# A change to a kernel

A Trainium2 kernel in Tile. Each change is traced through the code before it is run; then its result is given, and at the end why.

## The inputs

From the reference program:

~~~python
D_MODEL = 1024
BATCH = 1
SEQ = 512
DEPTH = 2
GRID_W = 64
CTX_LEN = 256
N_EVEN = (DEPTH + 1) // 2
N_ODD = DEPTH // 2
HEAD_DIM_A = 64
E_A = D_MODEL
HEADS_A = E_A // HEAD_DIM_A
E_B = D_MODEL
LORA_W = 64
LORA_A = 64
SHORT_CONV = 3
E_C = 2 * D_MODEL
CONF_CONV = 31
PROJ_EVEN = 4 * E_A + 4 * E_B
EVEN_SPLITS = [E_A, 2 * E_A, 3 * E_A, 4 * E_A, 4 * E_A + E_B, 4 * E_A + 2 * E_B, 4 * E_A + 3 * E_B]
RMS_EPS = 1e-6
LN_EPS = 1e-5
GN_EPS = 64e-5
kernel_name = "hybrid_rwkv7_shortconv_conformer_dit"
_drawn_inputs = setup_inputs
def setup_inputs(seed: int = 0) -> dict:
    key = jax.random.key(seed)
    ks = iter(jax.random.split(key, 40))
    nrm = lambda shape, s: jax.random.normal(next(ks), shape, jnp.float32) * s
    uni = lambda shape, lo, hi: jax.random.uniform(next(ks), shape, jnp.float32, lo, hi)
    D = D_MODEL
    return {
        "x": nrm((BATCH, SEQ, D), 1.0),
        "c": nrm((BATCH, D), 1.0),
        "ctx": nrm((BATCH, CTX_LEN, D), 1.0),
        "c_ctx": nrm((D,), 1.0),
        "mod_w": nrm((DEPTH, D, 3 * D), 0.5 * D ** -0.5),
        "mod_b": nrm((DEPTH, 3 * D), 0.01),
        "g_pre": 1.0 + nrm((DEPTH, D), 0.02),
        "g_post": 1.0 + nrm((DEPTH, D), 0.02),
        "ev_w_in": nrm((N_EVEN, D, PROJ_EVEN), D ** -0.5),
        "ev_w_out": nrm((N_EVEN, E_A + E_B, D), (E_A + E_B) ** -0.5),
        "ev_mu_rkv": uni((N_EVEN, 3, E_A), 0.0, 1.0),
        "ev_mu_wa": uni((N_EVEN, 2, D), 0.0, 1.0),
        "ev_w0": uni((N_EVEN, 2, E_A), -6.0, -0.5),
        "ev_w1": nrm((N_EVEN, 2, D, LORA_W), D ** -0.5),
        "ev_w2": nrm((N_EVEN, 2, LORA_W, E_A), 0.5 * LORA_W ** -0.5),
        "ev_a0": nrm((N_EVEN, 2, E_A), 0.1),
        "ev_a1": nrm((N_EVEN, 2, D, LORA_A), D ** -0.5),
        "ev_a2": nrm((N_EVEN, 2, LORA_A, E_A), 0.5 * LORA_A ** -0.5),
        "ev_k_k": 0.85 + nrm((N_EVEN, E_A), 0.05),
        "ev_k_a": 1.0 + nrm((N_EVEN, E_A), 0.05),
        "ev_r_k": nrm((N_EVEN, 2, HEADS_A, HEAD_DIM_A), 0.1),
        "ev_lnx_w": 1.0 + nrm((N_EVEN, E_A), 0.02),
        "ev_lnx_b": nrm((N_EVEN, E_A), 0.01),
        "ev_sc_w": nrm((N_EVEN, SHORT_CONV, E_B), SHORT_CONV ** -0.5),
        "od_w_in": nrm((N_ODD, D, 3 * E_C), D ** -0.5),
        "od_dw_w": nrm((N_ODD, CONF_CONV, E_C), CONF_CONV ** -0.5),
        "od_dw_b": nrm((N_ODD, E_C), 0.01),
        "od_ln_w": 1.0 + nrm((N_ODD, E_C), 0.02),
        "od_ln_b": nrm((N_ODD, E_C), 0.01),
        "od_w_out": nrm((N_ODD, E_C, D), E_C ** -0.5),
    }
def setup_inputs(seed=0):
    import zlib
    import numpy as np
    out = dict(_drawn_inputs(seed))
    spreads = {}
    factors = {'mod_b': 3.266,
     'g_pre': 3.867,
     'g_post': 6.965,
     'ev_mu_wa': 3.896,
     'ev_w1': 6.425,
     'ev_w2': 6.448,
     'ev_a0': 7.632,
     'ev_k_k': 22.088,
     'ev_k_a': 2.817,
     'ev_lnx_w': 200.0,
     'ev_lnx_b': 200.0,
     'od_dw_b': 8.0,
     'od_ln_w': 133.541,
     'od_ln_b': 200.0,
     'ctx': 3.237,
     'c_ctx': 7.036}
    for name, (base, spread) in spreads.items():
        noise = np.random.default_rng([zlib.crc32(name.encode()), seed]).standard_normal(out[name].shape)
        drawn = base * np.exp(spread * noise) if base else spread * noise
        out[name] = __import__('jax').numpy.asarray(drawn.astype(out[name].dtype))
    for name, factor in factors.items():
        out[name] = (out[name] * factor).astype(out[name].dtype)
    return out
~~~

## The kernel

This version passes the check below. Parts that the changes do not touch are left out, as marked.

~~~python
import math
from contextlib import ExitStack
import concourse.bass as bass
import concourse.tile as tile
from concourse import mybir
from concourse._compat import with_exitstack
F32 = mybir.dt.float32
F32R = mybir.dt.float32r
AF = mybir.ActivationFunctionType
ALU = mybir.AluOpType
PSUM = bass.MemoryType.PSUM
DRAM = bass.MemoryType.DRAM
P = 128
D = 1024
KT = 8
SEQ = 512
CTX = 256
TOK = CTX + SEQ
NPAIR = 8
CH = 64
NCTX = CTX // CH
NLAT = SEQ // CH
# ... lines 23 to 26 left out
KAPPA = math.exp(-0.5)
# ... lines 28 to 36 left out
def kernel_body(ctx: ExitStack, tc: tile.TileContext, I: dict, out: bass.AP):
    nc = tc.nc
    V, S, G, T = nc.vector, nc.scalar, nc.gpsimd, nc.tensor
    def mm(o, lhsT, rhs, start, stop):
        T.matmul(o, lhsT, rhs, start=start, stop=stop)
    def mm3(o, ah, al, bh, bl, start, stop):
        T.matmul(o, ah, bh, start=start, stop=False)
        T.matmul(o, ah, bl, start=False, stop=False)
        T.matmul(o, al, bh, start=False, stop=stop)
    cp = ctx.enter_context(tc.tile_pool(name="cp", bufs=1))
    dp = ctx.enter_context(tc.tile_pool(name="dp", bufs=1, space=DRAM))
    def const(name, shape, dt=F32):
# ... lines 49 to 55 stand in the diff
    epsr = const("epsr", [P, 3])
    G.memset(ones, 1.0)
    G.memset(epsr[:, 0:1], RMS_EPS)
    G.memset(epsr[:, 1:2], LN_EPS)
# ... lines 60 to 66 stand in the diff
        "g_pre0": I["g_pre"][0], "mod_b0": I["mod_b"][0], "c": I["c"][0], "c_ctx": I["c_ctx"],
        "mu_wa": I["ev_mu_wa"][0], "mu_rkv": I["ev_mu_rkv"][0], "w0": I["ev_w0"][0],
        "a0": I["ev_a0"][0], "k_k": I["ev_k_k"][0], "k_a": I["ev_k_a"][0], "r_k": I["ev_r_k"][0],
        "lnx_w": I["ev_lnx_w"][0], "lnx_b": I["ev_lnx_b"][0], "sc_w": I["ev_sc_w"][0],
        "mod_b1": I["mod_b"][1], "g_pre1": I["g_pre"][1], "g_post": I["g_post"],
        "ln_w": I["od_ln_w"][0], "ln_b": I["od_ln_b"][0],
# ... lines 73 to 78 left out
        for nm, n in grp:
            colpos[nm] = (gi, off, n)
            off += n
    def col(nm, j, n=1):
        gi, off, _ = colpos[nm]
        return colt[gi][:, off + j : off + j + n]
    s2 = const("s2", [P, KT, 2])
# ... lines 86 to 88 left out
    modc1 = const("modc1", [P, 24])
    gsc1 = const("gsc1", [P, 8])
    tanhT = const("tanhT", [P, TOK])
    xaT = const("xaT", [P, TOK])
    ysp = dp.tile([16, P, SEQ], F32, tag="ysp", name="ysp")
    w_in = I["ev_w_in"][0]
    with ExitStack() as l0:
        hpool = l0.enter_context(tc.tile_pool(name="hpool", bufs=1))
# ... lines 97 to 108 stand in the diff
            for j in range(2):
                nc.sync.dma_start(tokt[:, j, :], I["ctx"][0, j * P : (j + 1) * P, :])
            for j in range(4):
                nc.sync.dma_start(tokt[:, 2 + j, :], I["x"][0, j * P : (j + 1) * P, :])
            for gi, grp in enumerate((COLS_A, COLS_B, COLS_C)):
                rows = sp.tile([P, P], F32, tag=f"rows{gi}", name=f"rows{gi}")
                n_all = 0
                for nm, n in grp:
                    src = colsrc[nm]
                    while len(src.shape) > 1:
                        src = src.flatten() if False else src.rearrange(
                            "a b -> (a b)" if len(src.shape) == 2 else "a b c -> (a b c)")
                    nc.scalar.dma_start(rows[n_all : n_all + n, :], src.rearrange("(a b) -> a b", b=P))
                    n_all += n
                pt = ps_at(f"rowsT{gi}")
                T.transpose(pt[:, :n_all], rows[:n_all, :], ident[:n_all, :n_all])
# ... lines 125 to 136 stand in the diff
                                   in1=col("g_pre0", 0, 8).unsqueeze(2).to_broadcast([P, 8, 2]),
                                   op0=ALU.add, op1=ALU.mult)
            ss = sp.tile([P, 6], F32, tag="ss", name="ss")
            junk = sp.tile([P, D], F32, tag="junk", name="junk")
            for j in range(6):
                S.activation(junk, tokt[:, j, :], AF.Square, accum_out=ss[:, j : j + 1])
            rs = sp.tile([P, 6], F32, tag="rs", name="rs")
            S.activation(rs, ss, AF.Sqrt, bias=epsr[:, 0:1], scale=1.0 / D)
# ... lines 145 to 157 left out
            for z in range(2):
                nc.scalar.dma_start(w1c[:, :, z, :], I["ev_w1"][0, z].rearrange("(k p) r -> p k r", p=P))
                nc.scalar.dma_start(a1c[:, :, z, :], I["ev_a1"][0, z].rearrange("(k p) r -> p k r", p=P))
            pwl, pal = ps_mm("pwl"), ps_mm("pal")
            pwc = ps_at("pwc")
            for kt in range(KT):
                hp = sp2.tile([P, 772], F32, tag="hp", name=f"hp{kt}")
                for c0 in (0, 257, 771):
                    G.memset(hp[:, c0 : c0 + (2 if c0 == 257 else 1)], 0.0)
                for (z, o0, n, d0) in ((1, 0, CTX, 1), (0, CTX, SEQ, 259)):
# ... lines 168 to 176 stand in the diff
                for (zi, nm, w, pl) in ((0, "w", w1c, pwl), (1, "a", a1c, pal)):
                    xw = sp2.tile([P, 770], F32, tag="xw" + nm, name=f"xw{nm}{kt}")
                    V.scalar_tensor_tensor(out=xw, in0=dh, scalar=col("mu_wa", zi * 8 + kt), in1=hp[:, 1:771],
                                           op0=ALU.mult, op1=ALU.add)
                    lhs = w[:, kt].rearrange("p a b -> p (a b)")
                    mm(pl, lhs, xw[:, 258:770], kt == 0, kt == KT - 1)
                    mm(pwc[:, zi * CTX : (zi + 1) * CTX], lhs, xw[:, 0:CTX], kt == 0 and zi == 0, kt == KT - 1 and zi == 1)
            S.activation(tanhT[:, 0:CTX], pwc[:, 0:CTX], AF.Tanh)
# ... lines 185 to 308 stand in the diff
                    V.tensor_scalar(out=bon, in0=kd, scalar1=col("r_k", p), scalar2=None, op0=ALU.mult)
                elif lat:
# ... lines 311 to 338 stand in the diff
                        pav = pa[:, : 4 * wdt].rearrange("p (c x) -> p c x", x=wdt)
# ... lines 340 to 365 stand in the diff
            G.memset(X.rearrange("p s t -> p (s t)")[:, 0:1024:33], 1.0)
            for i in range(30, 0, -1):
                m = 31 - i
                tv = tmp[:, : i * m].rearrange("p (a b) -> p a b", b=m)
# ... lines 370 to 530 stand in the diff
            return lp.tile(shape, dt, tag=name, name=name)
        gg = big("gg", [P, 2, D])
        h1h = big("h1h", [P, KT, SEQ], F32R)
        h1l = big("h1l", [P, KT, SEQ], F32R)
        x1d = dp.tile([4, P, D], F32, tag="x1d", name="x1d")
        def w2k(name, dt=F32R):
            return lp.tile([P, 512], dt, tag="w2k", name=name, bufs=40)
        def split(src, name):
            raw = lp.tile([P, 512], F32, tag="raw", name=name + "r", bufs=6)
            dst = raw if len(src.shape) == 2 else raw.rearrange("p (k c) -> p k c", c=src.shape[2])
# ... lines 541 to 545 left out
        with ExitStack() as mo:
            mps = mo.enter_context(tc.tile_pool(name="mps", bufs=1, space=PSUM))
            mp1 = mps.tile([P, 32], F32, tag="mp1", name="mp1")
            for kt in range(KT):
                for q in range(4):
                    mw = lp.tile([P, D], F32, tag="xr", name=f"mw1_{kt}{q}", bufs=8)
                    src = I["mod_w"][0, :, 2048:3072] if q == 0 else I["mod_w"][1, :, (q - 1) * D : q * D]
# ... lines 553 to 563 left out
            for j in range(4):
                pg = mps.tile([P, 512], F32, tag="pg", name=f"pgb{j}", bufs=2)
# ... lines 566 to 606 left out
        cps = l1.enter_context(tc.tile_pool(name="cps", bufs=1, space=PSUM))
# ... lines 608 to 697 left out
        for j in range(16):
# ... lines 699 to 701 left out
            for half in range(2):
                wh, wl = split(src[:, 4 * half : 4 * half + 4, :], f"wz{j}{half}")
                for k in range(4):
                    kt = 4 * half + k
# ... lines 706 to 715 left out
        for mp_ in range(2):
            acc = [[pm_(f"f{mp_}{i}{n}") for n in range(2)] for i in range(2)]
            for j in range(16):
                yh, yl = ys[j]
                for n in range(2):
                    wh, wl = split(w2[j * P : (j + 1) * P, n * 512 : n * 512 + 512], f"wf{mp_}{j}{n}")
# ... lines 722 to 730 left out
def _consts():
    import numpy as np
    f = np.float32
    ident = np.eye(P, dtype=f)
    blk = np.zeros((P, P), f)
# ... lines 736 to 740 left out
    for half in range(2):
# ... lines 742 to 748 left out
    scm = np.ones((P, NLAT * 66), f)
# ... lines 750 to 764 left out
        fwd[r + 1], ker[r + 1] = xr, gi - gr
        fwd[r + 2], ker[r + 2] = xi, gr + gi
        inv[:, r] = yr + yi
        inv[:, r + 1] = yi
        inv[:, r + 2] = -yr
# ... lines 770 to 776 stand in the diff
        "ev_mu_wa", "ev_w0", "ev_w1", "ev_w2", "ev_a0", "ev_a1", "ev_a2", "ev_k_k", "ev_k_a", "ev_r_k",
        "ev_lnx_w", "ev_lnx_b", "ev_sc_w", "od_w_in", "od_dw_w", "od_dw_b", "od_ln_w", "od_ln_b", "od_w_out"]
def kernel(**inputs):
    import numpy as _np
    import concourse.bacc as _bacc
# ... lines 782 to 797 left out
~~~

## The check

Each version is built for the chip and then run in the instruction-level simulator with its race detector on. The run must end, and the outputs must be finite and agree with the reference within bounds. A version can fail by a data race, a semaphore race, a deadlock, NaN or inf, wrong values, a read of memory that it has not written, or a refusal by the build. The simulator fills memory that was never written with NaN and refuses most reads of bytes that still belong to an earlier tile. Tile gives a tile its slot at its first write; tiles of one tag take their slots in the order in which the code first writes them, while other ready work may be reordered; a deadlock over slots is found when the kernel is built. The race detector takes semaphore waits and drains, with what follows from them, as order. Queue order serves between TensorE's matmuls and transposes, except in the row-tile case below; on another engine it does not order a compute instruction's write after an earlier compute instruction's read, whatever the distance. It also counts as data races, when nothing orders them, two engines on one PSUM bank and 32-partition quadrant, reads included; two matmuls from different row tiles of one tiling mode into one bank and quadrant; and two Pool instructions in which different Q7 cores both read or both write the same 16 partitions, the cores being counted from each operand's start partition. A wait on an engine's compute instruction covers its earlier compute instructions. Most reads of SBUF or PSUM bytes last written under another tensor's name are refused, padding included.

## Change 1, to the kernel above

~~~diff
--- before.py
+++ after.py
@@ -49,7 +49,7 @@
         return cp.tile(shape, dt, tag=name, name=name)
     ident = const("ident", [P, P])
     blk = const("blk", [P, P])
-    blkm = const("blkm", [P, P])
+    ctr = const("ctr", [P, P])
     maskE = const("maskE", [P, 2, P])
     scm = const("scm", [P, NLAT * 66])
     ones = const("ones", [P, P])
@@ -60,7 +60,7 @@
     G.memset(epsr[:, 2:3], GN_EPS)
     nc.sync.dma_start(ident, I["ident"])
     nc.scalar.dma_start(blk, I["blk"])
-    nc.scalar.dma_start(blkm, I["blkm"])
+    nc.scalar.dma_start(ctr, I["ctr"])
     nc.scalar.dma_start(maskE, I["maskE"])
     nc.scalar.dma_start(scm, I["scm"])
     colsrc = {
@@ -97,12 +97,12 @@
         wp = l0.enter_context(tc.tile_pool(name="wp", bufs=2))
         ps = l0.enter_context(tc.tile_pool(name="ps", bufs=1, space=PSUM))
         def ps_mm(name):
-            return ps.tile([P, 512], F32, tag="mm", name=name, bufs=3)
+            return ps.tile([P, 512], F32, tag="mm", name=name, bufs=2)
         def ps_at(name):
             return ps.tile([P, 512], F32, tag="at", name=name, bufs=2)
-        hh = hpool.tile([P, KT, TOK], F32R, tag="hh", name="hh")
-        hl = hpool.tile([P, KT, TOK], F32R, tag="hl", name="hl")
-        with ExitStack() as st:
+        hlat = tuple(hpool.tile([P, KT, SEQ], F32R, tag=t, name=t) for t in ("hlh", "hll"))
+        def start(hch, hcl):
+            st = ExitStack()
             sp = st.enter_context(tc.tile_pool(name="sp", bufs=1))
             sp2 = st.enter_context(tc.tile_pool(name="sp2", bufs=2))
             tokt = sp.tile([P, 6, D], F32, tag="tokt", name="tokt")
@@ -125,12 +125,14 @@
                 V.tensor_copy(colt[gi], pt[:, :n_all])
             S.activation(s2[:, :, 0], col("c", 0, 8), AF.Silu)
             S.activation(s2[:, :, 1], col("c_ctx", 0, 8), AF.Silu)
-            mp = ps.tile([P, 16, 2], F32, tag="uh", name="mp")
+            mp = ps.tile([P, 16, 2], F32, tag="zo", name="mp", bufs=2)
             for kt in range(KT):
-                mw = sp2.tile([P, 2048], F32, tag="mw", name=f"mw{kt}", bufs=3)
-                nc.gpsimd.dma_start(mw, I["mod_w"][0, kt * P : (kt + 1) * P, 0:2048])
-                for j in range(16):
-                    mm(mp[:, j, :], mw[:, j * P : (j + 1) * P], s2[:, kt, :], kt == 0 and j == 0, kt == KT - 1 and j == 15)
+                for q in range(2):
+                    mw = sp2.tile([P, D], F32, tag="mw", name=f"mw{kt}{q}", bufs=5)
+                    nc.gpsimd.dma_start(mw, I["mod_w"][0, kt * P : (kt + 1) * P, q * D : (q + 1) * D])
+                    for j in range(8):
+                        mm(mp[:, 8 * q + j, :], mw[:, j * P : (j + 1) * P], s2[:, kt, :],
+                           kt == 0 and q == 0 and j == 0, kt == KT - 1 and q == 1 and j == 7)
             V.tensor_tensor(out=modc0, in0=mp, in1=col("mod_b0", 0, 16).unsqueeze(2).to_broadcast([P, 16, 2]),
                             op=ALU.add)
             V.scalar_tensor_tensor(out=gsc0, in0=modc0[:, 8:16, :], scalar=1.0,
@@ -168,9 +170,9 @@
                     V.tensor_scalar(out=hp[:, d0 : d0 + n], in0=xT[:, kt, o0 : o0 + n],
                                     scalar1=gsc0[:, kt, z : z + 1], scalar2=modc0[:, kt, z : z + 1],
                                     op0=ALU.mult, op1=ALU.add)
-                    S.copy(hh[:, kt, o0 : o0 + n], hp[:, d0 : d0 + n])
-                    V.tensor_tensor(out=hl[:, kt, o0 : o0 + n], in0=hp[:, d0 : d0 + n], in1=hh[:, kt, o0 : o0 + n],
-                                    op=ALU.subtract)
+                    dh_, dl_ = (hch, hcl) if z else hlat
+                    S.copy(dh_[:, kt, :], hp[:, d0 : d0 + n])
+                    V.tensor_tensor(out=dl_[:, kt, :], in0=hp[:, d0 : d0 + n], in1=dh_[:, kt, :], op=ALU.subtract)
                 dh = sp2.tile([P, 770], F32, tag="dh", name=f"dh{kt}")
                 G.tensor_tensor(out=dh, in0=hp[:, 0:770], in1=hp[:, 2:772], op=ALU.add)
                 V.scalar_tensor_tensor(out=dh, in0=dh, scalar=0.5, in1=hp[:, 1:771], op0=ALU.mult, op1=ALU.subtract)
@@ -185,124 +187,120 @@
             S.activation(tanhT[:, CTX:], pwl, AF.Tanh)
             S.copy(xaT[:, 0:CTX], pwc[:, CTX : 2 * CTX])
             S.copy(xaT[:, CTX:], pal)
-        wk = l0.enter_context(tc.tile_pool(name="wk", bufs=1))
-        def persist(name, shape):
-            return wk.tile(shape, F32, tag=name, name=name)
-        raw = persist("raw", [P, SEQ + 2])
-        cx = persist("cx", [P, NLAT, 66])
-        sg = persist("sg", [P, NLAT, 66])
-        Nt = persist("Nt", [P, 32, 32])
-        TT = persist("TT", [P, 32, 64])
-        H0 = persist("H0", [P, NPAIR, 2, P])
-        omu = persist("omu", [P, 24])
-        hmu = persist("hmu", [P, 24])
-        oka = persist("oka", [P, 8])
-        G.memset(raw[:, 0:1], 0.0)
+            st.close()
+        cvp = l0.enter_context(tc.tile_pool(name="cvp", bufs=1))
+        cx = cvp.tile([P, NLAT, 66], F32, tag="cx", name="cx")
+        H0 = cvp.tile([P, NPAIR, 2, P], F32, tag="H0", name="H0")
+        omu = cvp.tile([P, 24], F32, tag="omu", name="omu")
+        hmu = cvp.tile([P, 24], F32, tag="hmu", name="hmu")
+        hka = cvp.tile([P, 8], F32, tag="hka", name="hka")
+        oka = cvp.tile([P, 8], F32, tag="oka", name="oka")
+        hcol = cvp.tile([P, 80], F32, tag="hcol", name="hcol")
         G.memset(cx[:, :, 0:66:65], 0.0)
-        G.memset(sg[:, :, 0:66:65], 0.0)
-        G.memset(Nt, 0.0)
-        G.memset(TT, 0.0)
-        uh = ps.tile([P, 512], F32, tag="uh", name="uh", bufs=1)
-        V.memset(uh, 0.0)
-        V.tensor_scalar(out=omu, in0=col("mu_rkv", 0, 24), scalar1=-1.0, scalar2=1.0, op0=ALU.mult, op1=ALU.add)
-        V.tensor_scalar(out=hmu, in0=col("mu_rkv", 0, 24), scalar1=0.5, scalar2=None, op0=ALU.mult)
-        V.tensor_scalar(out=oka, in0=col("k_a", 0, 8), scalar1=-1.0, scalar2=1.0, op0=ALU.mult, op1=ALU.add)
+        uhs = [ps.tile([P, 512], F32, tag=f"uh{i}", name=f"uh{i}") for i in range(2)]
+        for u in uhs:
+            V.memset(u, 0.0)
+        half = {}
+        def hc(nmh, j):
+            return hcol[:, half[nmh] + j : half[nmh] + j + 1]
+        env = {}
         def load_w(cb, name):
-            wr = wp.tile([P, KT, P], F32, tag="wr", name="wr" + name, bufs=2)
-            nc.sync.dma_start(wr, w_in[:, cb * P : (cb + 1) * P].rearrange("(k p) c -> p k c", p=P))
-            wh = wp.tile([P, KT, P], F32R, tag="wh", name="wh" + name)
-            wl = wp.tile([P, KT, P], F32R, tag="wl", name="wl" + name)
-            S.copy(wh, wr)
-            V.tensor_tensor(out=wl, in0=wr, in1=wh, op=ALU.subtract)
-            return wh, wl
-        def proj(w, o, t0, n):
+            hv = []
+            for b in range(2):
+                wr = wp.tile([P, 4, P], F32, tag="wr", name=f"wr{name}{b}", bufs=4)
+                nc.sync.dma_start(wr, w_in[b * 512 : b * 512 + 512, cb * P : (cb + 1) * P].rearrange(
+                    "(k p) c -> p k c", p=P))
+                wh = wp.tile([P, 4, P], F32R, tag="wh", name=f"wh{name}{b}", bufs=3)
+                wl = wp.tile([P, 4, P], F32R, tag="wl", name=f"wl{name}{b}", bufs=3)
+                S.copy(wh, wr)
+                V.tensor_tensor(out=wl, in0=wr, in1=wh, op=ALU.subtract)
+                hv.append((wh, wl))
+            return hv
+        def proj(w, o, h, n):
             for kt in range(KT):
-                mm3(o, w[0][:, kt, :], w[1][:, kt, :], hh[:, kt, t0 : t0 + n], hl[:, kt, t0 : t0 + n],
-                    kt == 0, kt == KT - 1)
-        def tl(tag, name, n=SEQ, bufs=1):
-            return wk.tile([P, SEQ], F32, tag=tag, name=name, bufs=bufs)[:, :n]
+                wh, wl = w[kt // 4]
+                mm3(o, wh[:, kt % 4, :], wl[:, kt % 4, :], h[0][:, kt, :], h[1][:, kt, :], kt == 0, kt == KT - 1)
         def ch3(t):
             return t.rearrange("p (c x) -> p c x", x=CH)
-        def shifted(p, which, nm, t0, n):
+        def tl(tag, name, n, bufs=1):
+            return env["wk"].tile([P, env["n"]], F32, tag=tag, name=name, bufs=bufs)[:, :n]
+        def shifted(p, which, nm, n):
             w = load_w(which * 8 + p, nm)
             pl = ps_mm("p" + nm)[:, :n]
-            proj(w, pl, t0, n)
+            proj(w, pl, env["h"], n)
             j = which * 8 + p
             res = tl("rkv"[which] + "_", nm, n)
-            sh = tl("tmp", "sh" + nm, n, 4)
+            sh = tl("tmp", "sh" + nm, n, 3)
+            raw = env["raw"]
             S.copy(raw[:, 1 : n + 1], pl)
-            G.memset(raw[:, n + 1 : n + 2], 0.0)
             S.activation(res, pl, AF.Copy, scale=omu[:, j : j + 1])
             G.tensor_tensor(out=sh, in0=raw[:, 0:n], in1=raw[:, 2 : n + 2], op=ALU.add)
             V.scalar_tensor_tensor(out=res, in0=sh, scalar=hmu[:, j : j + 1], in1=res, op0=ALU.mult, op1=ALU.add)
             return res
-        def rnorm(src, n, floor, bias, name):
-            c = tl("tmp", "rnc" + name, n, 4)
-            V.transpose(c, src)
-            nb = n // 32
-            q = wk.tile([P, SEQ // 32], F32, tag="rnq", name="rnq" + name, bufs=2)
-            cv = c.rearrange("p (a b) -> p a b", b=32)[:, :, 0]
-            if bias is None:
-                S.activation(q[:, :nb], cv, AF.Sqrt)
-                V.tensor_scalar(out=q[:, :nb], in0=q[:, :nb], scalar1=floor, scalar2=None, op0=ALU.max)
-            else:
-                S.activation(q[:, :nb], cv, AF.Sqrt, bias=bias)
-            V.reciprocal(q[:, :nb], q[:, :nb])
-            r = tl("tmp", "rr" + name, n, 4)
-            V.transpose(r.rearrange("p (a b) -> p a b", b=32), q[:, :nb].unsqueeze(2).to_broadcast([P, nb, 32]))
-            return r
-        def prep(p, lat):
-            st = {"lat": lat}
+        def prep(p, lat, q0):
+            wk = env["wk"]
             t0, n, nch = (CTX, SEQ, NLAT) if lat else (0, CTX, NCTX)
             nm = ("l" if lat else "c") + str(p)
             wdt = P if lat else CH
+            nq = 2 * nch
+            st = {"lat": lat, "nm": nm, "p": p, "nch": nch, "q0": q0}
             lw = wk.tile([P, 2, P], F32, tag="lw", name="lw" + nm, bufs=2)
             for z in range(2):
                 nc.scalar.dma_start(lw[64 * z : 64 * z + 64, 0, :], I["ev_w2"][0, z, :, p * P : (p + 1) * P])
                 nc.scalar.dma_start(lw[64 * z : 64 * z + 64, 1, :], I["ev_a2"][0, z, :, p * P : (p + 1) * P])
-            k_ = shifted(p, 1, "k" + nm, t0, n)
-            v_ = shifted(p, 2, "v" + nm, t0, n)
-            r_ = shifted(p, 0, "r" + nm, t0, n) if lat else None
-            sq = tl("tmp", "sq" + nm, n, 4)
+            k_ = shifted(p, 1, "k" + nm, n)
+            v_ = shifted(p, 2, "v" + nm, n)
+            r_ = shifted(p, 0, "r" + nm, n) if lat else None
+            sq = tl("tmp", "sq" + nm, n, 3)
             S.activation(sq, k_, AF.Square, scale=col("k_k", p))
             pl = ps_at("ss" + nm)[:, :n]
             mm(pl, blk, sq, True, True)
-            rk = rnorm(pl, n, 1e-12, None, "k" + nm)
+            ct = tl("tmp", "rnc" + nm, n, 3)
+            V.transpose(ct, pl)
+            nb = n // 32
+            rq = wk.tile([P, nb], F32, tag="rnq", name="rnq" + nm, bufs=2)
+            S.activation(rq, ct.rearrange("p (a b) -> p a b", b=32)[:, :, 0], AF.Sqrt)
+            V.tensor_scalar(out=rq, in0=rq, scalar1=1e-12, scalar2=None, op0=ALU.max)
+            V.reciprocal(rq, rq)
+            rk = tl("tmp", "rr" + nm, n, 3)
+            V.transpose(rk.rearrange("p (a b) -> p a b", b=32), rq.unsqueeze(2).to_broadcast([P, nb, 32]))
             kk = tl("kk", "kk" + nm, n)
             V.scalar_tensor_tensor(out=kk, in0=k_, scalar=col("k_k", p), in1=rk, op0=ALU.mult, op1=ALU.mult)
-            UV = wk.tile([P, NLAT, P], F32, tag="UV", name="UV" + nm)
+            UV = wk.tile([P, nch, P], F32, tag="UV", name="UV" + nm, bufs=env["nb"])
             for g in range(nch // 4):
                 pv = ps_at(f"pv{nm}{g}")
                 for c in range(4):
-                    mm(pv[64:128, c * P : (c + 1) * P], v_[:, (4 * g + c) * CH : (4 * g + c + 1) * CH], ident, True, True)
+                    mm(pv[64:128, c * P : (c + 1) * P], v_[:, (4 * g + c) * CH : (4 * g + c + 1) * CH], ctr, True, True)
                 S.copy(UV[64:128, 4 * g : 4 * g + 4, :], pv[64:128].rearrange("p (c x) -> p c x", x=P))
-            st["UV"] = UV
-            st["PC"], st["AR"], st["BKt"], st["E"] = [], [], [], {}
-            st["N12"] = wk.tile([P, 2 * NLAT, 32], F32, tag="N12", name="N12" + nm)
+            E = wk.tile([P, 2, nq, wdt], F32, tag="E", name="E" + nm, bufs=env["nb"])
+            st["UV"], st["E"] = UV, E
+            st["PC"], st["AR"], st["BKt"] = [], [], []
             if lat:
-                bon = tl("bon", "bon" + nm)
+                bon = tl("bon", "bon" + nm, n, 2)
             for z in range(2):
                 rows = slice(64 * z, 64 * z + 64)
                 ts = slice(t0, t0 + n)
+                sg = env["sg"]
                 pl = ps_at(f"lw{nm}{z}")[:, :n]
                 mm(pl, lw[rows, 0, :], tanhT[rows, ts], True, True)
-                S.activation(sg[:, :nch, 1:65], ch3(pl), AF.Sigmoid, bias=col("w0", z * 8 + p))
+                S.activation(sg[:, :, 1:65], ch3(pl), AF.Tanh, bias=hc("w0", z * 8 + p), scale=0.5)
+                V.tensor_scalar(out=sg[:, :, 1:65], in0=sg[:, :, 1:65], scalar1=1.0, scalar2=None, op0=ALU.add)
                 pl = ps_at(f"la{nm}{z}")[:, :n]
                 mm(pl, lw[rows, 1, :], xaT[rows, ts], True, True)
-                a = tl(f"a{z}", f"a{nm}{z}", n)
-                S.activation(a, pl, AF.Sigmoid, bias=col("a0", z * 8 + p))
-                cum = wk.tile([P, NLAT, 66], F32, tag="P", name=f"P{nm}{z}")[:, :nch, :]
+                a = tl("a", f"a{nm}{z}", n, 1)
+                S.activation(a, pl, AF.Tanh, bias=hc("a0", z * 8 + p), scale=0.5)
+                cum = wk.tile([P, nch, 66], F32, tag="P", name=f"P{nm}{z}")
                 cumf = cum.rearrange("p c x -> p (c x)")
-                sgf = sg[:, :nch, :].rearrange("p c x -> p (c x)")
+                sgf = sg.rearrange("p c x -> p (c x)")
                 V.tensor_tensor_scan(cumf, scm[:, : nch * 66], sgf if z == 0 else sgf[:, ::-1], 0.0, ALU.mult, ALU.add)
-                iP = ch3(tl("tmp", f"iP{nm}{z}", n, 4))
-                S.activation(iP, cum[:, :, 1:65], AF.Exp, scale=KAPPA)
-                S.activation(cum, cum, AF.Exp, scale=-KAPPA)
-                PC = wk.tile([P, NLAT], F32, tag=f"PC{z}", name=f"PC{nm}{z}", bufs=2)
-                G.tensor_copy(PC[:, :nch], cum[:, :, 64])
+                iP = ch3(tl("tmp", f"iP{nm}{z}", n, 3))
+                S.activation(iP, cum[:, :, 1:65], AF.Exp, scale=0.5 * KAPPA)
+                S.activation(cum, cum, AF.Exp, scale=-0.5 * KAPPA)
+                PC = wk.tile([P, nch], F32, tag=f"PC{z}", name=f"PC{nm}{z}", bufs=2 * env["nb"])
+                G.tensor_copy(PC, cum[:, :, 64])
                 st["PC"].append(PC)
                 kd = tl("kd", f"kd{nm}{z}", n)
-                V.tensor_scalar(out=kd, in0=a, scalar1=col("k_a", p), scalar2=oka[:, p : p + 1],
+                V.tensor_scalar(out=kd, in0=a, scalar1=hka[:, p : p + 1], scalar2=oka[:, p : p + 1],
                                 op0=ALU.mult, op1=ALU.add)
                 V.tensor_tensor(out=kd, in0=kd, in1=k_, op=ALU.mult)
                 if lat and z == 0:
@@ -311,28 +309,25 @@
                     V.scalar_tensor_tensor(out=bon, in0=kd, scalar=col("r_k", 8 + p), in1=bon,
                                            op0=ALU.mult, op1=ALU.add)
                     V.tensor_tensor(out=bon, in0=bon, in1=r_, op=ALU.mult)
-                V.tensor_tensor(out=a, in0=a, in1=kk, op=ALU.mult)
-                AR = wk.tile([P, NLAT, P], F32, tag=f"AR{z}", name=f"AR{nm}{z}")
-                BK = wk.tile([P, NLAT, P], F32, tag="BK", name=f"BK{nm}{z}")
-                kka, ba, kdc = ch3(kk), ch3(a), ch3(kd)
-                Pr = cum
-                iPr = iP
+                V.scalar_tensor_tensor(out=a, in0=a, scalar=1.0, in1=kk, op0=ALU.add, op1=ALU.mult)
+                AR = wk.tile([P, nch, wdt], F32, tag="AR", name=f"AR{nm}{z}", bufs=3 if lat else 8)
+                BK = wk.tile([P, nch, P], F32, tag="BK", name=f"BK{nm}{z}")
+                kka, ba, kdc, Pr, iPr = ch3(kk), ch3(a), ch3(kd), cum, iP
                 if z:
                     Pr, iPr = Pr[:, ::-1, :], iP[:, ::-1, :]
                     kka, ba = kka[:, :, ::-1], ba[:, :, ::-1]
-                V.scalar_tensor_tensor(out=AR[:, :nch, 0:CH], in0=kka, scalar=-1.0, in1=Pr[:, :, 0:CH],
+                V.scalar_tensor_tensor(out=AR[:, :, 0:CH], in0=kka, scalar=-1.0, in1=Pr[:, :, 0:CH],
                                        op0=ALU.mult, op1=ALU.mult)
                 if lat:
                     Pi = Pr[:, :, 1:65]
                     V.tensor_tensor(out=AR[:, :, CH:], in0=ch3(r_), in1=Pi[:, :, ::-1] if z else Pi, op=ALU.mult)
-                V.tensor_tensor(out=BK[:, :nch, 0:CH], in0=ba, in1=iPr, op=ALU.mult)
-                V.tensor_tensor(out=BK[:, :nch, CH:], in0=kdc, in1=iPr[:, :, ::-1] if z else iPr, op=ALU.mult)
+                V.scalar_tensor_tensor(out=BK[:, :, 0:CH], in0=ba, scalar=0.5, in1=iPr, op0=ALU.mult, op1=ALU.mult)
+                V.tensor_tensor(out=BK[:, :, CH:], in0=kdc, in1=iPr[:, :, ::-1] if z else iPr, op=ALU.mult)
                 st["AR"].append(AR)
-                BKt = wk.tile([P, NLAT, P], F32, tag=f"BKt{z}", name=f"BKt{nm}{z}")
+                BKt = wk.tile([P, nch, P], F32, tag="BKt", name=f"BKt{nm}{z}", bufs=3 if lat else 8)
                 st["BKt"].append(BKt)
                 for g in range(nch // 4):
-                    E = wk.tile([P, 2, 4, P], F32, tag=f"E{z}{g}", name=f"E{nm}{z}{g}")
-                    st["E"][z, g] = E
+                    u0 = z * nch + 4 * g
                     for h in range(2):
                         hs = slice(64 * h, 64 * h + 64)
                         pa = ps_at(f"pa{nm}{z}{g}{h}")
@@ -340,26 +335,27 @@
                         for c in range(4):
                             cc = 4 * g + c
                             mm(pav[:, c, :], BK[hs, cc, :], AR[hs, cc, 0:wdt], True, True)
-                        V.tensor_tensor(out=E[:, h, :, 0:wdt], in0=pav,
+                        V.tensor_tensor(out=E[:, h, u0 : u0 + 4, :], in0=pav,
                                         in1=maskE[:, z : z + 1, 0:wdt].to_broadcast([P, 4, wdt]), op=ALU.mult)
-                        q0 = z * nch + 4 * g
-                        for b in range(2):
-                            S.copy(Nt[64 * h + 32 * b : 64 * h + 32 * b + 32, q0 : q0 + 4, :],
-                                   E[32 * b : 32 * b + 32, h, :, 32 * b : 32 * b + 32])
-                        G.tensor_copy(st["N12"][64 * h : 64 * h + 32, q0 : q0 + 4, :], E[0:32, h, :, 32:64])
                 for g in range(nch // 4):
                     pb = ps_at(f"pb{nm}{z}{g}")
                     for c in range(4):
                         T.transpose(pb[:, c * P : (c + 1) * P], BK[:, 4 * g + c, :], ident)
                     S.copy(BKt[:, 4 * g : 4 * g + 4, :], pb.rearrange("p (c x) -> p c x", x=P))
+            Nt = env["Nt"]
+            for h in range(2):
+                for b in range(2):
+                    bs = slice(32 * b, 32 * b + 32)
+                    S.copy(Nt[64 * h + 32 * b : 64 * h + 32 * b + 32, q0 : q0 + nq, :], E[bs, h, :, bs])
             if lat:
                 pb = ps_at("pbon" + nm)
                 mm(pb, blk, bon, True, True)
-                V.tensor_tensor(out=bon, in0=pb, in1=v_, op=ALU.mult)
+                V.scalar_tensor_tensor(out=bon, in0=pb, scalar=0.5, in1=v_, op0=ALU.mult, op1=ALU.mult)
                 st["bv"] = bon
-            solve(nm, nch, st)
             return st
-        def solve(nm, nch, st):
+        def solve(sts):
+            wk, Nt = env["wk"], env["Nt"]
+            nm = sts[0]["nm"]
             X = wk.tile([P, 32, 32], F32, tag="X", name="X" + nm)
             V.transpose(X.rearrange("p s t -> p t s"), Nt.rearrange("p q t -> p t q"))
             tmp = wk.tile([P, 256], F32, tag="xtmp", name="xtmp" + nm)
@@ -370,161 +366,204 @@
                 G.tensor_tensor(out=tv, in0=X[:, :i, i : i + 1].to_broadcast([P, i, m]),
                                 in1=X[:, i : i + 1, i + 1 :].to_broadcast([P, i, m]), op=ALU.mult)
                 G.tensor_tensor(out=X[:, :i, i + 1 :], in0=X[:, :i, i + 1 :], in1=tv, op=ALU.add)
-            V.transpose(TT[:, :, 32:64].rearrange("p q t -> p t q"), X.rearrange("p s t -> p t s"))
-            V.transpose(Nt.rearrange("p q s -> p s q"), X)
-            N12 = st["N12"]
-            nq = 2 * nch
-            for h in range(2):
-                r1 = slice(64 * h, 64 * h + 32)
-                V.tensor_copy(TT[r1, 0:nq, 0:32], TT[r1, 0:nq, 32:64])
-            pg = ps_at("pg" + nm)
-            for h in range(2):
-                r1, r2 = slice(64 * h, 64 * h + 32), slice(64 * h + 32, 64 * h + 64)
-                for q in range(nq):
-                    mm(pg[r2, q * 32 : q * 32 + 32], N12[r1, q, :], Nt[r1, q, :], True, True)
-                S.copy(N12[r2, 0:nq, :], pg[r2, : nq * 32].rearrange("p (c x) -> p c x", x=32))
-            px = ps_at("px" + nm)
-            for h in range(2):
-                r1, r2 = slice(64 * h, 64 * h + 32), slice(64 * h + 32, 64 * h + 64)
-                for q in range(nq):
-                    mm(px[r1, q * 32 : q * 32 + 32], N12[r2, q, :], TT[r2, q, 32:64], True, True)
-                S.copy(TT[r1, 0:nq, 32:64], px[r1, : nq * 32].rearrange("p (c x) -> p c x", x=32))
-            V.tensor_copy(TT[0:64, 16 : 16 + nq, :], TT[64:128, 0:nq, :])
+            R1 = Nt
+            R2 = wk.tile([P, 32, 32], F32, tag="R2", name="R2" + nm)
+            V.transpose(R1.rearrange("p q t -> p t q"), X.rearrange("p s t -> p t s"))
+            V.transpose(R2.rearrange("p q s -> p s q"), X)
+            for st in sts:
+                E, nch, q0, nmp = st["E"], st["nch"], st["q0"], st["nm"]
+                nq = 2 * nch
+                N12 = wk.tile([P, nq, 32], F32, tag="N12", name="N12" + nmp)
+                Gs = N12
+                G.tensor_copy(N12[64:96], E[0:32, 1, :, 32:64])
+                for h in range(2):
+                    for b in range(2):
+                        src = R1[64 * h + 32 * b : 64 * h + 32 * b + 32, q0 : q0 + nq, :]
+                        bs = slice(32 * b, 32 * b + 32)
+                        V.tensor_copy(E[bs, h, :, bs], src)
+                pg = ps_at("pg" + nmp)
+                px = ps_at("px" + nmp)
+                for h in range(2):
+                    r1, r2 = slice(64 * h, 64 * h + 32), slice(64 * h + 32, 64 * h + 64)
+                    for q in range(nq):
+                        lh = N12[64:96, q, :] if h else E[0:32, 0, q, 32:64]
+                        mm(pg[r2, q * 32 : q * 32 + 32], lh, R2[r1, q0 + q, :], True, True)
+                    S.copy(Gs[r2], pg[r2, : nq * 32].rearrange("p (c x) -> p c x", x=32))
+                for h in range(2):
+                    r1, r2 = slice(64 * h, 64 * h + 32), slice(64 * h + 32, 64 * h + 64)
+                    for q in range(nq):
+                        mm(px[r1, q * 32 : q * 32 + 32], Gs[r2, q, :], R1[r2, q0 + q, :], True, True)
+                    S.copy(E[0:32, h, :, 32:64], px[r1, : nq * 32].rearrange("p (c x) -> p c x", x=32))
         def two(t, ca, cb):
             lo, hi = min(ca, cb), max(ca, cb)
             return t[:, lo : hi + 1 : hi - lo, :]
-        def chain(p, st):
-            lat = st["lat"]
-            nch = NLAT if lat else NCTX
-            nm = ("l" if lat else "c") + str(p)
+        def scale_H(st, H, i):
+            t = env["wk"].tile([P, 2, P], F32, tag="HP", name=f"HP{st['nm']}_{i}", bufs=env["nh"])
+            for z in range(2):
+                V.tensor_scalar(out=t[:, z, :], in0=H[:, z, :], scalar1=st["PC"][z][:, i : i + 1], scalar2=None,
+                                op0=ALU.mult)
+            return t
+        def chain_step(st, i):
+            wk = env["wk"]
+            lat, nch, nm, p = st["lat"], st["nch"], st["nm"], st["p"]
             UV, E, BKt, AR, PC = st["UV"], st["E"], st["BKt"], st["AR"], st["PC"]
             W = P if lat else CH
-            if lat:
-                Osb = wk.tile([P, NLAT, P], F32, tag="Osb", name=f"Osb{p}")
-            def scale_H(H, i):
-                t = wk.tile([P, 2, P], F32, tag="HP", name=f"HP{nm}_{i}", bufs=2)
-                for z in range(2):
-                    G.tensor_scalar(out=t[:, z, :], in0=H[:, z, :], scalar1=PC[z][:, i : i + 1], scalar2=None,
-                                    op0=ALU.mult)
-                return t
-            H = H0[:, p] if lat else None
-            HP = scale_H(H, 0) if lat else None
-            for i in range(nch):
-                cs = (i, nch - 1 - i)
-                zo = ps.tile([P, 2, P], F32, tag="zo", name=f"zo{nm}_{i}", bufs=2)
+            uh = uhs[p % 2]
+            if i == 0:
+                st["H"] = H0[:, p] if lat else None
+                st["HP"] = scale_H(st, st["H"], 0) if lat else None
+                if lat:
+                    st["O"] = wk.tile([P, NLAT, P], F32, tag="Osb", name=f"Osb{p}")
+            H, HP = st["H"], st["HP"]
+            cs = (i, nch - 1 - i)
+            zo = ps.tile([P, 2, P], F32, tag="zo", name=f"zo{nm}_{i}", bufs=2)
+            for z in range(2):
+                c = cs[z]
+                if H is not None:
+                    mm(zo[0:W, z, :], AR[z][:, c, 0:W], H[:, z, :], z == 0, False)
+                for h in range(2):
+                    mm(zo[0:64, z, 64 * h : 64 * h + 64], E[64:128, h, z * nch + c, 0:CH],
+                       UV[64:128, c, 64 * h : 64 * h + 64], H is None and z == 0 and h == 0, z == 1 and h == 1)
+            Zs = wk.tile([64, 2, P], F32, tag="Zs", name=f"Zs{nm}_{i}", bufs=2)
+            V.tensor_copy(Zs, zo[0:64])
+            for z in range(2):
+                for h in range(2):
+                    mm(uh[0:64, z * P + 64 * h : z * P + 64 * h + 64], E[0:64, h, z * nch + cs[z], 0:CH],
+                       Zs[:, z, 64 * h : 64 * h + 64], True, True)
+            uv = uh[0:64, 0:256].rearrange("p (z x) -> p z x", x=P)
+            if cs[1] < cs[0]:
+                uv = uv[:, ::-1, :]
+            S.copy(two(UV[0:64], *cs), uv)
+            if not lat or i < nch - 1:
                 for z in range(2):
                     c = cs[z]
-                    if H is not None:
-                        mm(zo[0:W, z, :], AR[z][:, c, 0:W], H[:, z, :], z == 0, False)
                     for h in range(2):
-                        mm(zo[0:64, z, 64 * h : 64 * h + 64], E[z, c // 4][64:128, h, c % 4, 0:CH],
-                           UV[64:128, c, 64 * h : 64 * h + 64], H is None and z == 0 and h == 0, z == 1 and h == 1)
-                Zs = wk.tile([64, 2, P], F32, tag="Zs", name=f"Zs{nm}_{i}", bufs=2)
-                V.tensor_copy(Zs, zo[0:64])
+                        hs = slice(64 * h, 64 * h + 64)
+                        o = 256 + z * P + 64 * h
+                        mm(uh[hs, o : o + 64], BKt[z][:, c, hs], UV[:, c, hs], True, True)
+                if not lat and i == nch - 1:
+                    Hn = H0[:, p]
+                else:
+                    Hn = wk.tile([P, 2, P], F32, tag="H", name=f"H{nm}_{i}", bufs=env["nh"])
                 for z in range(2):
-                    q = z * nch + cs[z]
+                    pc = PC[z][:, i : i + 1]
+                    src = uh[:, 256 + z * P : 256 + (z + 1) * P]
+                    if H is None:
+                        V.tensor_scalar(out=Hn[:, z, :], in0=src, scalar1=pc, scalar2=None, op0=ALU.mult)
+                    else:
+                        V.scalar_tensor_tensor(out=Hn[:, z, :], in0=src, scalar=pc, in1=HP[:, z, :],
+                                               op0=ALU.mult, op1=ALU.add)
+                st["H"] = Hn
+                if i < nch - (2 if lat else 1):
+                    st["HP"] = scale_H(st, Hn, i + 1)
+            if lat:
+                for z in range(2):
+                    c = cs[z]
                     for h in range(2):
-                        mm(uh[0:64, z * P + 64 * h : z * P + 64 * h + 64], TT[0:64, 16 * h + q, :],
-                           Zs[:, z, 64 * h : 64 * h + 64], True, True)
-                uv = uh[0:64, 0:256].rearrange("p (z x) -> p z x", x=P)
+                        hs = slice(64 * h, 64 * h + 64)
+                        mm(zo[64:128, z, hs], E[:, h, z * nch + c, CH:], UV[:, c, hs], False, z == 1 and h == 1)
+                src = zo[64:128]
                 if cs[1] < cs[0]:
-                    uv = uv[:, ::-1, :]
-                S.copy(two(UV[0:64], *cs), uv)
-                if not lat or i < nch - 1:
-                    for z in range(2):
-                        c = cs[z]
-                        for h in range(2):
-                            hs = slice(64 * h, 64 * h + 64)
-                            o = 256 + z * P + 64 * h
-                            mm(uh[hs, o : o + 64], BKt[z][:, c, hs], UV[:, c, hs], True, True)
-                    if not lat and i == nch - 1:
-                        Hn = H0[:, p]
-                    else:
-                        Hn = wk.tile([P, 2, P], F32, tag="H", name=f"H{nm}_{i}", bufs=2)
-                    for z in range(2):
-                        pc = PC[z][:, i : i + 1]
-                        src = uh[:, 256 + z * P : 256 + (z + 1) * P]
-                        if H is None:
-                            V.tensor_scalar(out=Hn[:, z, :], in0=src, scalar1=pc, scalar2=None, op0=ALU.mult)
-                        else:
-                            V.scalar_tensor_tensor(out=Hn[:, z, :], in0=src, scalar=pc, in1=HP[:, z, :],
-                                                   op0=ALU.mult, op1=ALU.add)
-                    H = Hn
-                    if i < nch - (2 if lat else 1):
-                        HP = scale_H(H, i + 1)
-                if lat:
-                    for z in range(2):
-                        c = cs[z]
-                        for h in range(2):
-                            hs = slice(64 * h, 64 * h + 64)
-                            mm(zo[64:128, z, hs], E[z, c // 4][:, h, c % 4, CH:], UV[:, c, hs], False, z == 1 and h == 1)
-                    src = zo[64:128]
-                    if cs[1] < cs[0]:
-                        src = src[:, ::-1, :]
-                    dst = two(Osb[64:128], *cs)
-                    if i < nch // 2:
-                        V.tensor_copy(dst, src)
-                    else:
-                        V.tensor_tensor(out=dst, in0=src, in1=dst, op=ALU.add)
-            if lat:
-                finish(p, st, Osb)
+                    src = src[:, ::-1, :]
+                dst = two(st["O"][64:128], *cs)
+                if i < nch // 2:
+                    S.copy(dst, src)
+                else:
+                    V.tensor_tensor(out=dst, in0=src, in1=dst, op=ALU.add)
         def gate(p, cb, nm):
             w = load_w(cb + p, f"{nm}{p}")
             pz = ps_mm(f"p{nm}{p}")
-            proj(w, pz, CTX, SEQ)
-            g = tl("gz" + nm, f"g{nm}{p}")
-            S.activation(g, pz, AF.Sigmoid)
-            V.tensor_tensor(out=g, in0=pz, in1=g, op=ALU.mult)
+            proj(w, pz, hlat, SEQ)
+            g = cvp.tile([P, SEQ], F32, tag="gz", name=f"g{nm}{p}", bufs=2)
+            S.activation(g, pz, AF.Tanh, scale=0.5)
+            V.scalar_tensor_tensor(out=g, in0=g, scalar=1.0, in1=pz, op0=ALU.add, op1=ALU.mult)
             return g
-        def finish(p, st, Osb):
-            gz = gate(p, 24, "za")
+        def finish(st):
+            wk, p, Osb = env["wk"], st["p"], st["O"]
+            O3 = Osb[64:128].rearrange("p c (h x) -> p (c h) x", x=CH)
+            sq = wk.tile([P, NLAT * 2, CH], F32, tag="X", name=f"osq{p}")
+            S.activation(sq[64:128], O3, AF.Square)
+            rq = wk.tile([P, 16], F32, tag="orq", name=f"orq{p}")
+            V.tensor_reduce(rq[64:128], sq[64:128], mybir.AxisListType.X, ALU.add)
+            S.activation(rq[64:128], rq[64:128], AF.Sqrt, bias=epsr[64:128, 2:3], scale=1.0 / CH)
+            V.reciprocal(rq[64:128], rq[64:128])
+            V.tensor_tensor(out=O3, in0=O3, in1=rq[64:128].unsqueeze(2).to_broadcast([64, 16, CH]), op=ALU.mult)
             po = ps_at(f"po{p}")
             for c in range(NLAT):
                 T.transpose(po[:, c * CH : (c + 1) * CH], Osb[64:128, c, :], ident[64:128, 64:128])
-            oT = tl("oT", f"oT{p}")
-            S.copy(oT, po)
-            pm = ps_at(f"pm{p}")
-            mm(pm, blkm, oT, True, True)
-            V.tensor_tensor(out=oT, in0=oT, in1=pm, op=ALU.subtract)
-            sq = tl("tmp", f"osq{p}", SEQ, 4)
-            S.activation(sq, oT, AF.Square)
-            pv = ps_at(f"pvar{p}")
-            mm(pv, blkm, sq, True, True)
-            rs = rnorm(pv, SEQ, None, epsr[:, 2:3], f"o{p}")
-            V.tensor_tensor(out=oT, in0=oT, in1=rs, op=ALU.mult)
-            V.scalar_tensor_tensor(out=oT, in0=oT, scalar=col("lnx_w", p), in1=st["bv"], op0=ALU.mult, op1=ALU.add)
-            V.scalar_tensor_tensor(out=oT, in0=oT, scalar=col("lnx_b", p), in1=gz, op0=ALU.add, op1=ALU.mult)
+            gz = gate(p, 24, "za")
+            oT = tl("tmp", f"oT{p}", SEQ, 3)
+            V.scalar_tensor_tensor(out=oT, in0=po, scalar=hc("lnx_w", p), in1=st["bv"], op0=ALU.mult, op1=ALU.add)
+            V.scalar_tensor_tensor(out=oT, in0=oT, scalar=hc("lnx_b", p), in1=gz, op0=ALU.add, op1=ALU.mult)
             nc.sync.dma_start(ysp[p], oT)
         def conv_branch(p):
             w = load_w(40 + p, f"cg{p}")
             pcg = ps_mm(f"pcg{p}")
-            proj(w, pcg, CTX, SEQ)
-            cg = tl("cg", f"cg{p}")
+            proj(w, pcg, hlat, SEQ)
+            cg = cvp.tile([P, SEQ], F32, tag="cg", name=f"cg{p}")
             S.copy(cg, pcg)
             w = load_w(48 + p, f"xb{p}")
             pxb = ps_mm(f"pxb{p}")
-            proj(w, pxb, CTX, SEQ)
+            proj(w, pxb, hlat, SEQ)
             V.tensor_tensor(out=cx[:, :, 1:65], in0=ch3(pxb), in1=ch3(cg), op=ALU.mult)
-            yb = tl("yb", f"yb{p}")
-            V.tensor_scalar(out=ch3(yb), in0=cx[:, :, 0:64], scalar1=col("sc_w", p), scalar2=None, op0=ALU.mult)
+            yb = cvp.tile([P, SEQ], F32, tag="yb", name=f"yb{p}")
+            V.tensor_scalar(out=ch3(yb), in0=cx[:, :, 0:64], scalar1=hc("sc_w", p), scalar2=None, op0=ALU.mult)
             for j in (1, 2):
-                V.scalar_tensor_tensor(out=ch3(yb), in0=cx[:, :, j : j + 64], scalar=col("sc_w", 8 * j + p),
+                V.scalar_tensor_tensor(out=ch3(yb), in0=cx[:, :, j : j + 64], scalar=hc("sc_w", 8 * j + p),
                                        in1=ch3(yb), op0=ALU.mult, op1=ALU.add)
             w = load_w(32 + p, f"bg{p}")
             pbg = ps_mm(f"pbg{p}")
-            proj(w, pbg, CTX, SEQ)
+            proj(w, pbg, hlat, SEQ)
             V.tensor_tensor(out=yb, in0=pbg, in1=yb, op=ALU.mult)
             gz = gate(p, 56, "zb")
             G.tensor_tensor(out=yb, in0=yb, in1=gz, op=ALU.mult)
             nc.sync.dma_start(ysp[8 + p], yb)
-        work = [(p, False) for p in range(NPAIR)] + [(p, True) for p in range(NPAIR)]
-        st = prep(*work[0])
-        for i, (p, lat) in enumerate(work):
-            chain(p, st)
-            if i + 1 < len(work):
-                st = prep(*work[i + 1])
-            if i >= NPAIR:
-                conv_branch(p)
+        def phase(pool, lat):
+            n, nch = (SEQ, NLAT) if lat else (CTX, NCTX)
+            env.update(wk=pool, n=n, h=hlat if lat else (hch, hcl), nb=2 if lat else 4, nh=2 if lat else 8)
+            for nm, shape in (("raw", [P, n + 2]), ("sg", [P, nch, 66]), ("Nt", [P, 32, 32])):
+                env[nm] = pool.tile(shape, F32, tag=nm, name=nm + str(lat))
+            G.memset(env["raw"][:, 0 : n + 2 : n + 1], 0.0)
+            G.memset(env["sg"][:, :, 0:66:65], 0.0)
+            if lat:
+                G.memset(env["Nt"], 0.0)
+        with ExitStack() as pc_:
+            pch = pc_.enter_context(tc.tile_pool(name="pch", bufs=1))
+            hch = pch.tile([P, KT, CTX], F32R, tag="hch", name="hch")
+            hcl = pch.tile([P, KT, CTX], F32R, tag="hcl", name="hcl")
+            start(hch, hcl)
+            V.tensor_scalar(out=omu, in0=col("mu_rkv", 0, 24), scalar1=-1.0, scalar2=1.0, op0=ALU.mult, op1=ALU.add)
+            V.tensor_scalar(out=hmu, in0=col("mu_rkv", 0, 24), scalar1=0.5, scalar2=None, op0=ALU.mult)
+            V.tensor_scalar(out=hka, in0=col("k_a", 0, 8), scalar1=0.5, scalar2=None, op0=ALU.mult)
+            V.tensor_scalar(out=oka, in0=hka, scalar1=-1.0, scalar2=1.0, op0=ALU.mult, op1=ALU.add)
+            ho = 0
+            for nmh, nh in (("w0", 16), ("a0", 16), ("lnx_w", 8), ("lnx_b", 8), ("sc_w", 24)):
+                V.tensor_scalar(out=hcol[:, ho : ho + nh], in0=col(nmh, 0, nh), scalar1=0.5, scalar2=None, op0=ALU.mult)
+                half[nmh] = ho
+                ho += nh
+            pcx = pc_.enter_context(tc.tile_pool(name="pcx", bufs=1))
+            phase(pcx, False)
+            for b in range(2):
+                sts = [prep(4 * b + j, False, 8 * j) for j in range(4)]
+                solve(sts)
+                for i in range(NCTX):
+                    for st in sts:
+                        chain_step(st, i)
+                for j in range(4):
+                    conv_branch(4 * b + j)
+        with ExitStack() as pl_:
+            plt = pl_.enter_context(tc.tile_pool(name="plt", bufs=1))
+            phase(plt, True)
+            sts = [prep(0, True, 0)]
+            solve(sts[0:1])
+            for p in range(NPAIR):
+                if p + 1 < NPAIR:
+                    sts.append(prep(p + 1, True, 0))
+                for i in range(NLAT):
+                    chain_step(sts[p], i)
+                if p + 1 < NPAIR:
+                    solve(sts[p + 1 : p + 2])
+                finish(sts[p])
     with ExitStack() as l1:
         lp = l1.enter_context(tc.tile_pool(name="lp", bufs=1))
         def big(name, shape, dt=F32):
@@ -770,7 +809,7 @@
     inv[:, NPROD - 1] = 1
     dbe = np.zeros((NPROD, 1))
     dbe[NPROD - 1] = 1
-    return {"ident": ident, "blk": blk, "blkm": blk / f(64), "maskE": m, "scm": scm,
+    return {"ident": ident, "blk": blk, "ctr": ident - blk / f(64), "maskE": m, "scm": scm,
             "dfw": np.concatenate([fwd.T, fwd.T], 0).astype(f), "dft": ker.T.astype(f).copy(),
             "dbe": dbe.astype(f), "dinv": inv.T.astype(f).copy()}
 _INS = ["x", "c", "ctx", "c_ctx", "mod_w", "mod_b", "g_pre", "g_post", "ev_w_in", "ev_w_out", "ev_mu_rkv",
~~~

### Trace

1. Hunks in order.
- Constants: `blkm` becomes `ctr = ident - blk/64`, same [P,P].
- PSUM: tag mm goes from 3 to 2 bufs. `hh/hl` split into `hlat` (hpool) and `hch/hcl` (pch).
- `start()` wraps the opening. `mp` moves to tag zo, and `mw` becomes 5 slots of [P,1024].
- hp copies: destination picked by `z`.
- New pool cvp, tiles uh0/uh1, half-scaled columns in `hcol`, `load_w` in halves, Sigmoid replaced by Tanh.
- prep: one E tile per work item, Nt slots from `q0`, AR/BKt with 3 or 8 bufs.
- solve: writes the inverse into E itself and runs over a list.
- chain becomes `chain_step`. finish normalises by rows. There are two phases with pools pcx and plt.

2. PSUM banks: mm 2, at 2, zo 2, uh0 and uh1. That is 8, the bank count in the Trainium skill's PSUM page. `pwl, pal` take both mm slots in start and nothing later there asks for mm.

3. `mp` group: first matmul kt=0,q=0,j=0 starts; last kt=7,q=1,j=7 stops. Columns 8q+j run 0..15. The rest find their bits clear and overwrite once, then add. Sound.

4. Split h: the loop gives (z=1, o0=0, n=256, d0=1) and (0,256,512,259). z=1 takes `hch`, 256 wide; z=0 takes `hlat`, 512 wide. The shapes match. `hch` is bound before `start(hch, hcl)` and before `phase`.

5. Algebra of tanh. sigma = (1+t)/2 with t = tanh(0.5x + 0.5b), and `hc` holds 0.5b.
- sg = t+1 = 2 sigma, Exp scale 0.5*KAPPA: equal. Pads 0 and 65 stay zero, as only 1:65 is touched.
- kd: k_a*sigma + 1 - k_a = hka*t + 1 - hka, and oka is computed from `hka`. Equal.
- b: (a+1)*kk, then 0.5 in BK. Equal.
- Gate: (t+1)*z = 2 silu(z). Halves sit in lnx_w, lnx_b, `pb*0.5*v_` and sc_w. Equal.
- hcol: 16+16+8+8+24 = 72 of 80 columns.

6. Centring. `mm(pv..., v_..., ctr)` removes each head's mean over value channels. U, H and O are linear in v with operators acting on other axes, so O arrives centred, and dropping `pm` is right. The bonus uses uncentred `v_`, as before. Variance: square, reduce over x of [64,16,64], Sqrt(scale 1/64, GN_EPS), reciprocal. `O3` and `rq` both start at partition 64, one quadrant. The argument order of `V.tensor_reduce(rq, sq, X, add)` cannot be confirmed from the printed lines.

7. Does E serve as the old TT? TT rows r1 held R1 in columns 0:32 and px in 32:64; rows r2 held zero in 0:32 and R1 in 32:64. E[bs,h,:,bs] gets R1, E[0:32,h,:,32:64] gets px, and E[32:64,h,:,0:32] is the below-diagonal block. The mask lines are left out, but the old solve treated these blocks as upper triangular, which needs this block masked to zero. E rows 64:128 and columns CH: stay untouched for the later reads.

8. Order inside solve. For h=0 pg reads E[0:32,0,q,32:64] before S writes px there; this is a dependency on one tile. For h=1 N12[64:96] is copied by Pool from E[0:32,1] first, and rows 64:96 match R2[64:96]. Gs[r2] fills 32:64 and 96:128, disjoint from it. The px result at 64:96 goes to E[0:32,1] with one input. Row tiles: pg writes quadrant 1 from row 0 and quadrant 3 from row 64; px writes quadrants 0 and 2. No quadrant gets two row tiles.

9. Nt coverage. Context: q0 = 0,8,16,24 with nq = 8 and four 32-partition blocks fill all 32x128, so no memset is needed. Latent: memset, then slots 0:16. After solve(0), slots 16:32 hold identities; in solve(1) the diagonal is reset to 1 and off-diagonals are zero, so they stay identity. R1 = Nt is consumed inside solve before the next prep writes it.

10. chain_step, context. i=0: H None, first zo matmul starts. H and HP are made for i=0..2, four work items each; 8 slots hold two steps. i=3 writes `H0[:, p]` using HP of i=2. Latent: HP0 at i=0, HP1..HP6 afterwards, H through i=6, i=7 reads H6. Two slots suffice. Off-diagonal blocks of uh0 and uh1 were zeroed by `V.memset(u, 0.0)`, and every matmul there only overwrites its own columns; `start` clears bits, not data.

11. O: i=0 writes chunks 0 and 7, i=3 writes 3 and 4, i=4 adds to 4 and 3, i=7 to 7 and 0. Each is written once before an add.

12. Can AR with 3 slots lock? prep(0) takes two, prep(1) z=0 the third; prep(1) z=1 needs AR0, freed after chain(0) step 7. That chain comes later in code. Its tags are HP, zo, Zs, H and Osb, and uh0; none is taken by prep(1). So chain(0) is ready work and proceeds. BKt does not block: its slot frees after chain(0) step 6, before AR's, and pb comes behind the pa tiles, which need AR. solve(1) takes X, then osq(0) takes X: both follow chain(0). E, UV and bon with 2 slots are refilled at prep(2), after finish(0). `a`, `P` and BK with one slot are freed by z=0 consumers. No cycle.

13. Weights: wh/wl 3 slots; the second half of the next load waits for the current proj only. The mm pair drains by its evacuations.

14. Space, latent phase, bytes. cp: 5216 for ident to epsr, 6144 for tanhT/xaT, about 1500 for columns and small tiles, so about 12.9K. hpool 32768, wp 20480, cvp about 19072. plt: raw 2080, sg 2112, Nt 4096, lw 2048, k/v/r 6144, tmp 6144, rnq 128, kk 2048, UV 8192, E 32768, bon 4096, a 2048, P 2112, PC 256, kd 2048, AR 12288, BK 4096, BKt 12288, X 4096, xtmp 1024, R2 4096, N12 2048, HP, Zs and H 6144, Osb 4096, orq 64: 126560. Sum about 211.7K against about 212,800 usable. It fits by about 1 KiB; lines 73 to 78 and 86 to 88 could move it.

15. Start phase: 12.9K + 32768 + 20480 + 19072 + 16384, plus sp and sp2 near 108K (tokt, an xT of 24576, mw 20480, hp/dh/xw 24656, w1c/a1c, junk, rows), gives about 210K. Tight as well, partly on lines left out. Context is about 200K.

16. Names: `half` is rebound by a loop in l1, after the last `hc` call. Pools close in stack order: sp2 and sp in start, then pcx, pch. cvp tiles are written before being read.

17. Weighing: the algebra, slot order and initialisation close. The riskiest new access is E[0:64,h,q,0:64] as the inverse, closed by the mask product plus the copies in solve. What remains is the narrow space and one call's argument order. The forecast is a pass, with a build refusal over space as the main alternative.

Verdict before the run: it passes the check (chance of passing: 77 in 100).

### Result

The version passed the check.

## Why change 1 passed

A near version deadlocked:

~~~text
DeadlockException: Deadlock detected!
Tile mw21_225 (needed by I-226, InstDMACopy from kernel.py::132) is waiting for a slot of tag 'mw' of pool 'sp2' (bufs=5); all of that tag's slots are held by mw00_175, mw01_185, mw10_195, mw11_205, mw20_215.
Tile hp2_486 (needed by I-487, InstMemset from kernel.py::168) is waiting for a slot of tag 'hp' of pool 'sp2' (bufs=2); all of that tag's slots are held by hp0_444, hp1_465.
Tile mp_174 (needed by I-177, InstMatmult from kernel.py::41) is waiting for a slot of tag 'uh0' of pool 'ps' (bufs=1); all of that tag's slots are held by uh0_110.
[cut]
~~~

From that version to this one:

~~~diff
--- before.py
+++ after.py
@@ -126,5 +126,5 @@
             S.activation(s2[:, :, 0], col("c", 0, 8), AF.Silu)
             S.activation(s2[:, :, 1], col("c_ctx", 0, 8), AF.Silu)
-            mp = ps.tile([P, 16, 2], F32, tag="uh0", name="mp")
+            mp = ps.tile([P, 16, 2], F32, tag="zo", name="mp", bufs=2)
             for kt in range(KT):
                 for q in range(2):
@@ -201,14 +201,5 @@
         for u in uhs:
             V.memset(u, 0.0)
-        V.tensor_scalar(out=omu, in0=col("mu_rkv", 0, 24), scalar1=-1.0, scalar2=1.0, op0=ALU.mult, op1=ALU.add)
-        V.tensor_scalar(out=hmu, in0=col("mu_rkv", 0, 24), scalar1=0.5, scalar2=None, op0=ALU.mult)
-        V.tensor_scalar(out=hka, in0=col("k_a", 0, 8), scalar1=0.5, scalar2=None, op0=ALU.mult)
-        V.tensor_scalar(out=oka, in0=hka, scalar1=-1.0, scalar2=1.0, op0=ALU.mult, op1=ALU.add)
         half = {}
-        ho = 0
-        for nmh, nh in (("w0", 16), ("a0", 16), ("lnx_w", 8), ("lnx_b", 8), ("sc_w", 24)):
-            V.tensor_scalar(out=hcol[:, ho : ho + nh], in0=col(nmh, 0, nh), scalar1=0.5, scalar2=None, op0=ALU.mult)
-            half[nmh] = ho
-            ho += nh
         def hc(nmh, j):
             return hcol[:, half[nmh] + j : half[nmh] + j + 1]
@@ -542,4 +533,13 @@
             hcl = pch.tile([P, KT, CTX], F32R, tag="hcl", name="hcl")
             start(hch, hcl)
+            V.tensor_scalar(out=omu, in0=col("mu_rkv", 0, 24), scalar1=-1.0, scalar2=1.0, op0=ALU.mult, op1=ALU.add)
+            V.tensor_scalar(out=hmu, in0=col("mu_rkv", 0, 24), scalar1=0.5, scalar2=None, op0=ALU.mult)
+            V.tensor_scalar(out=hka, in0=col("k_a", 0, 8), scalar1=0.5, scalar2=None, op0=ALU.mult)
+            V.tensor_scalar(out=oka, in0=hka, scalar1=-1.0, scalar2=1.0, op0=ALU.mult, op1=ALU.add)
+            ho = 0
+            for nmh, nh in (("w0", 16), ("a0", 16), ("lnx_w", 8), ("lnx_b", 8), ("sc_w", 24)):
+                V.tensor_scalar(out=hcol[:, ho : ho + nh], in0=col(nmh, 0, nh), scalar1=0.5, scalar2=None, op0=ALU.mult)
+                half[nmh] = ho
+                ho += nh
             pcx = pc_.enter_context(tc.tile_pool(name="pcx", bufs=1))
             phase(pcx, False)
~~~

The risky place is `mp` in `start`, because this change reorders its first write against the `uh` tiles. The old kernel gave `mp` tag `uh`. Its opening block ran before `V.memset(uh, 0.0)`, so `mp` was finished with the slot before `uh` took it.

Now the body of `start` runs only at the call `start(hch, hcl)`. By then `for u in uhs: V.memset(u, 0.0)` has been issued, and `chain_step` uses both tiles to the end of the latent phase. The near version kept `mp` on `uh0`, with one buffer. Its message says `mp_174` waits for tag `uh0`, held by `uh0_110`. The holder's later uses depend on `modc0`, which is read from `mp`, so the slot can never come free. The waits on `mw` and `hp` are likely followers: `mw` tiles are released by the blocked matmuls, and `hp` tiles by work behind them.

The line `mp = ps.tile([P, 16, 2], F32, tag="zo", name="mp", bufs=2)` prevents this. The other users of `zo` are the `chain_step` tiles, written later in code, and `mp` is dead after `modc0` is formed. The bank count stays 2+2+2+1+1 = 8, the number the PSUM page gives. The repair also moves the scalings that read `col(...)` from before `start(hch, hcl)` to after it. `start` fills `colt` with `V.tensor_copy(colt[gi], pt[:, :n_all])`, so the near version read those columns before that write. That is a second fault, which the deadlock message does not report. The deciding rule, that a slot is taken at first write in code order within a tag, is the checker's stated rule, and the message fits it.

On a chip. No chip run of this version is shown, and a pass in the simulator leaves that open.

The trace in hindsight. The forecast was right. Step 15's 24656 leaves out the 32-byte padding that step 14 counts, and is 24832 with it. Step 2's bank count and step 12's slot walk carried the forecast, but neither asked why `mp` left the `uh` tag or noticed that `uhs` are now written before `start` runs. That risk was never closed by name. Nor did the trace check that the `col(...)` scalings come after `start`, which fills `colt`. Step 14 recounts: 126560 bytes for `plt`, about 211,700 in all, about 1,100 below the roughly 212,800 usable. The pass settles its space doubt, step 15's, and step 6's argument order for `V.tensor_reduce`. Step 7 leaned on left-out mask lines; steps 14 and 15 estimated tiles whose lines are left out.

To carry over. When a block is wrapped in a function and called later, list each one-slot tag it shares with tiles written outside it, and check that the long-lived holder is not now written first.
